# A change to a kernel

A Trainium2 kernel in Tile. Each change is traced through the code before it is run; then its result is given, and at the end why.

## The inputs

From the reference program:

~~~python
D_MODEL = 2048
BATCH = 1
SEQ = 512
DEPTH = 2
CHUNK = 64
EPS = 1e-6
NEG = -1e30
CONV_K = 4
HD_A = 128
W_A = D_MODEL // 2
H_A = W_A // HD_A
LOOKBACK = 8
BAND = (LOOKBACK + 1) * CHUNK
REL_MAX = 256
H_B = 4
W_B = D_MODEL // 2
HD_B = W_B // H_B
FORGET_BIAS = 3.0
W_C = D_MODEL // 2
N_BLK_C = 8
BLK_C = W_C // N_BLK_C
C_RG = 8.0
HD_D = 128
W_D = D_MODEL // 2
H_D = W_D // HD_D
EV_SIZES = (W_A, W_A, W_A, W_A, W_B, W_B, W_B, W_B, W_B, 2 * H_B)
OD_SIZES = (W_C, W_C, W_D, W_D, W_D, W_D, H_D, H_D)
EV_IN = sum(EV_SIZES)
OD_IN = sum(OD_SIZES)
W_EV = W_A + W_B
W_OD = W_C + W_D
N_EVEN = (DEPTH + 1) // 2
N_ODD = DEPTH // 2
kernel_name = "hybrid_chunkattn_mlstm_rglru_gdn"
_drawn_inputs = setup_inputs
def setup_inputs(seed: int = 0) -> dict:
    key = jax.random.key(seed)
    ks = jax.random.split(key, 24)
    f32 = jnp.float32
    ne, no = N_EVEN, N_ODD
    def nrm(k, shape, scale):
        return scale * jax.random.normal(k, shape, f32)
    x = nrm(ks[0], (BATCH, SEQ, D_MODEL), 1.0)
    ev_norm = 1.0 + nrm(ks[1], (ne, D_MODEL), 0.05)
    ev_w_in = nrm(ks[2], (ne, D_MODEL, EV_IN), D_MODEL ** -0.5)
    ev_if_bias = jnp.concatenate([nrm(ks[3], (ne, H_B), 0.1), FORGET_BIAS + nrm(ks[4], (ne, H_B), 0.5)], axis=-1)
    ev_qn_gain = 1.0 + nrm(ks[5], (ne, HD_A), 0.05)
    ev_kn_gain = 1.0 + nrm(ks[6], (ne, HD_A), 0.05)
    ev_rel_bias = nrm(ks[7], (ne, H_A, 2 * REL_MAX + 1), 0.2)
    ev_w_out = nrm(ks[8], (ne, W_EV, D_MODEL), W_EV ** -0.5)
    od_norm = 1.0 + nrm(ks[9], (no, D_MODEL), 0.05)
    od_w_in = nrm(ks[10], (no, D_MODEL, OD_IN), D_MODEL ** -0.5)
    od_conv_c_w = nrm(ks[11], (no, CONV_K, W_C), CONV_K ** -0.5)
    od_conv_c_b = nrm(ks[12], (no, W_C), 0.01)
    od_gate_w = nrm(ks[13], (no, N_BLK_C, BLK_C, 2 * BLK_C), BLK_C ** -0.5)
    od_gate_b = nrm(ks[14], (no, 2 * W_C), 0.1)
    a0 = jax.random.uniform(ks[15], (no, W_C), f32, minval=0.9, maxval=0.999)
    sig = a0 ** (1.0 / C_RG)
    od_lambda = jnp.log(sig) - jnp.log1p(-sig)
    od_conv_d_w = nrm(ks[16], (no, CONV_K, 3 * W_D), CONV_K ** -0.5)
    od_a_log = jnp.log(jax.random.uniform(ks[17], (no, H_D), f32, minval=1.0, maxval=16.0))
    u = jax.random.uniform(ks[18], (no, H_D), f32)
    dt = jnp.exp(np.log(0.001) + u * (np.log(0.1) - np.log(0.001)))
    od_dt_bias = dt + jnp.log(-jnp.expm1(-dt))
    od_onorm = 1.0 + nrm(ks[19], (no, HD_D), 0.05)
    od_w_out = nrm(ks[20], (no, W_OD, D_MODEL), W_OD ** -0.5)
    return {"x": x, "ev_norm": ev_norm, "ev_w_in": ev_w_in, "ev_if_bias": ev_if_bias, "ev_qn_gain": ev_qn_gain, "ev_kn_gain": ev_kn_gain, "ev_rel_bias": ev_rel_bias, "ev_w_out": ev_w_out, "od_norm": od_norm, "od_w_in": od_w_in, "od_conv_c_w": od_conv_c_w, "od_conv_c_b": od_conv_c_b, "od_gate_w": od_gate_w, "od_gate_b": od_gate_b, "od_lambda": od_lambda, "od_conv_d_w": od_conv_d_w, "od_a_log": od_a_log, "od_dt_bias": od_dt_bias, "od_onorm": od_onorm, "od_w_out": od_w_out}
def setup_inputs(seed=0):
    import zlib
    import numpy as np
    out = dict(_drawn_inputs(seed))
    spreads = {}
    factors = {'ev_qn_gain': 8.0,
     'ev_kn_gain': 8.0,
     'ev_rel_bias': 6.326,
     'od_conv_c_b': 3.801,
     'od_gate_b': 6.434,
     'od_onorm': 3.581}
    for name, (base, spread) in spreads.items():
        noise = np.random.default_rng([zlib.crc32(name.encode()), seed]).standard_normal(out[name].shape)
        drawn = base * np.exp(spread * noise) if base else spread * noise
        out[name] = jnp.asarray(drawn.astype(out[name].dtype))
    for name, factor in factors.items():
        out[name] = (out[name] * factor).astype(out[name].dtype)
    return out
~~~

## The kernel

This version passes the check below. Parts that the changes do not touch are left out, as marked.

~~~python
from collections import deque
from contextlib import ExitStack
import concourse.bass as bass
import concourse.tile as tile
from concourse import mybir
from concourse.masks import make_identity
F32 = mybir.dt.float32
F32R = mybir.dt.float32r
I32 = mybir.dt.int32
AF = mybir.ActivationFunctionType
ALU = mybir.AluOpType
AX = mybir.AxisListType
PSUM = bass.MemoryType.PSUM
P = 128
# ... lines 15 to 24 stand in the diff
WARM = 11
EPS = 1e-6
NEG = -1e30
C_G0, C_G1, C_IFB, C_GQ, C_GK = 0, 16, 32, 33, 34
C_CW, C_CB, C_GBR, C_GBI, C_LAM = 35, 67, 75, 83, 91
C_DW, C_ALOG, C_DTB, C_ON = 99, 195, 196, 197
# ... lines 31 to 37 stand in the diff
    "sv.n": 300,
    "inv.tp": 12,
    "ml.s": 2, "ml.sum": 2, "ml.den": 4, "ml.pv": 2,
    "at.ss": 4, "at.sc": 5, "at.tr": 3, "at.pv": 7,
    "dk.silu": 5, "dk.tr": 7, "dk.kk": 5,
    "inv.z32": 4, "inv.t32": 2, "inv.z64": 4, "inv.t64": 2,
    "dh.kq": 5, "dh.vt": 1, "dh.first": 4, "dh.ks": 1, "dh.xr": 2, "dh.kv": 2, "dh.ss": 4,
    "lru.x": 2, "lru.g": 9,
}
class Net:
    def __init__(self, ctx, tc, a):
        self.tc, self.nc, self.a = tc, tc.nc, a
        nc = self.nc
        pool = lambda n, b, **k: ctx.enter_context(tc.tile_pool(name=n, bufs=b, **k))
        self.cp = pool("const", 1)
        self.actp = pool("act", 1)
        self.ep = pool("ev", 1)
        self.wp = pool("w", 1)
        self.pp = pool("pp", 4, space=PSUM)
        self.pm = pool("pm", 4, space=PSUM)
        self.dr = pool("dram", 1, space=bass.MemoryType.DRAM)
# ... lines 59 to 64 left out
        nc.scalar.activation(self.ones_r, self.ident, AF.Copy, bias=1.0, scale=0.0)
        self.ones = self.ones_r.bitcast(F32)
        self.zeros_r = self.cp.tile([P, P], F32R, name="zeros_r")
        nc.scalar.activation(self.zeros_r, self.ident, AF.Copy, scale=0.0)
        self.epsc = {}
        ps = self.psum("warm")
        for _ in range(WARM):
            nc.tensor.matmul(ps[:, :P], self.ident, self.ident, start=True, stop=True)
# ... lines 73 to 80 stand in the diff
    def col(self, c, n=1):
        return self.cst[:, c : c + n]
    def bias_col(self, v):
        if v not in self.epsc:
            t = self.cp.tile([P, 1], F32, name=self.uid("bc"))
# ... lines 86 to 88 left out
    def psum(self, label="pm"):
        return self.pm.tile([P, S], F32, tag="pm", name=self.uid(label.replace(".", "_") + "_"))
    def tmp(self, dtype=F32):
        return self.ep.tile([P, S], dtype, tag="tmp", name=self.uid("tmp"), bufs=TMPS)
    def ev(self, dtype=F32):
        return self.ep.tile([P, S + 4], dtype, tag="ev", name=self.uid("ev"), bufs=EVS)[:, :S]
    def ev2(self, dtype=F32):
        t = self.slot(dtype)
        return t[:, 0], t[:, 1]
    def small(self, n, w, tag="sm", bufs=8):
        return self.mp.tile([P, w], F32, tag=tag, name=self.uid(tag), bufs=bufs)[:n]
    def slot(self, dtype=F32):
# ... lines 101 to 143 stand in the diff
        for u in range(n):
            while self.ndma < min(n, u + 5 + AHEAD):
                self.load(self.ndma)
                self.ndma += 1
            while self.nsplit < min(n, u + 1 + AHEAD):
                self.split_weights(self.nsplit)
                self.nsplit += 1
# ... lines 151 to 161 stand in the diff
            ps, (h, l) = s["ps"], s.pop(k0)
            for j in range(KW):
                k = k0 + j
                x = self.x[s["act"], k]
                xh, xl = x[:, 0], x[:, 1]
                nc.tensor.matmul(ps, h[:, j, :], xh, start=k == 0, stop=False)
                nc.tensor.matmul(ps, h[:, j, :], xl, start=False, stop=False)
                nc.tensor.matmul(ps, l[:, j, :], xh, start=False, stop=k == KT - 1)
                if j == KW - 1 and k0 + KW == KT:
                    s["done"](ps)
# ... lines 172 to 183 stand in the diff
            s["ps"] = self.psum("gates")
            nc.tensor.matmul(s["ps"], self.zeros_r, self.x[s["act"], 0][:, 0], start=True, stop=False)
        ps = s["ps"]
        for j in range(KW):
            k = k0 + j
            nc.tensor.matmul(ps[32 * j : 32 * j + 32], s["g"][:, 32 * k : 32 * k + 32], self.raw.pop((s["act"], k)), start=False, stop=False)
        if k0 + KW == KT:
            nc.tensor.matmul(ps, self.zeros_r, self.x[s["act"], 0][:, 0], start=False, stop=True)
            s["done"](ps)
        self.tick()
    def unit_tok(self, s, k):
        nc = self.nc
        if k == 0:
            s["ps"] = [self.pp.tile([P, S], F32, tag="pp", name=self.uid("pp")) for _ in range(4)]
        h, l = [w.rearrange("p k f -> p (k f)") for w in s.pop(k)]
        x = self.x[s["act"], k]
        for b, ps in enumerate(s["ps"]):
            xh, xl = x[:, 0, b * P : b * P + P], x[:, 1, b * P : b * P + P]
            nc.tensor.matmul(ps, xh, h, start=k == 0, stop=False)
            nc.tensor.matmul(ps, xh, l, start=False, stop=False)
            nc.tensor.matmul(ps, xl, h, start=False, stop=k == KT - 1)
            if k == KT - 1:
                s["done"](b, ps)
            if b % 2:
                self.tick()
    def tick(self):
        while len(self.active) < self.nact and self.jobs:
            self.active.append(self.jobs.popleft())
        for g in list(self.active):
            if next(g, self) is self:
                self.active.remove(g)
# ... lines 215 to 227 stand in the diff
        def done(ps):
            nc = self.nc
            t = self.ep.tile([P, S + 4], F32, tag="ev", name=self.uid("cv"), bufs=EVS)
            nc.gpsimd.memset(t[:, 0:3], 0.0)
            nc.vector.tensor_tensor(t[:, 3 : S + 3], ps, self.rb, ALU.mult)
            self.t[key] = t
        return done
    def evict_tok(self, keys, rc):
        v = []
        def done(b, ps):
            nc = self.nc
            if b % 2 == 0:
                done.h = self.slot(F32R)
            h, l = done.h[:, b % 2], self.ev(F32R)
            r = self.rcol[:, rc + b : rc + b + 1]
            nc.scalar.activation(h, ps, AF.Copy, scale=r)
            nc.vector.scalar_tensor_tensor(l, ps, r, h.bitcast(F32), ALU.mult, ALU.subtract)
            v.append((h, l))
            if b == 3:
                for k in keys:
                    self.t[k] = v
        return done
    def weighted(self, op, v, f, p):
        for j, (i, c, q) in enumerate(((0, 0, 0), (1, 0, P), (2, 0, 2 * P), (2, 2 * P, 2 * P))):
            vt = [t[:, f : f + P] for t in v[j]]
            self.product(op[:, q:], vt, [t[:, c : c + S - q] for t in p[i]], start=j == 0, stop=j == 3)
    def keep(self, key):
# ... lines 255 to 260 stand in the diff
    def take(self, *keys):
        while any(k not in self.t for k in keys):
            yield
        r = [self.t.pop(k) for k in keys]
        return r if len(r) > 1 else r[0]
    def split(self, act, k, src, gain=None):
# ... lines 267 to 272 stand in the diff
            nc.scalar.activation(h, src, AF.Copy)
            nc.vector.tensor_tensor(l, src, h.bitcast(F32), ALU.subtract)
        else:
            nc.scalar.activation(h, src, AF.Copy, scale=gain)
            nc.vector.scalar_tensor_tensor(l, src, gain, h.bitcast(F32), ALU.mult, ALU.subtract)
    def rsqrt(self, ps, scale, eps, newton=True, out=None):
        nc = self.nc
        y = self.tmp()
        nc.scalar.activation(y, ps, AF.Ln, bias=self.bias_col(eps), scale=scale)
        nc.scalar.activation(y, y, AF.Exp, scale=-0.5)
        if newton:
            x = self.tmp()
            nc.vector.tensor_scalar(x, ps, scale, eps, ALU.mult, ALU.add)
# ... lines 286 to 289 left out
            nc.vector.tensor_tensor(y if out is None else out, y, x, ALU.mult)
# ... lines 291 to 293 left out
    def parts(self, src, w=S):
        h, l = self.ev(F32R)[:, :w], self.ev(F32R)[:, :w]
        self.nc.scalar.activation(h, src, AF.Copy)
        yield from self.wait("parts")
        self.nc.vector.tensor_tensor(l, src, h.bitcast(F32), ALU.subtract)
        return h, l
    def product(self, out, a, b, start=True, stop=True):
        mm = self.nc.tensor.matmul
        mm(out, a[0], b[0], start=start, stop=False)
        mm(out, a[0], b[1], start=False, stop=False)
        mm(out, a[1], b[0], start=False, stop=stop)
# ... lines 305 to 311 left out
        ps = self.psum(label)
        nc.tensor.matmul(ps, self.ones_r, h, start=True, stop=False)
        nc.tensor.matmul(ps, self.ones_r, l, start=False, stop=True)
# ... lines 315 to 321 left out
        for _ in range(3):
# ... lines 323 to 329 left out
        ps = self.psum("row")
        nc.tensor.matmul(ps, self.ones, acc, start=True, stop=True)
# ... lines 332 to 337 left out
        nc.scalar.activation(e, u, AF.Exp, scale=-1.0)
# ... lines 339 to 346 left out
    def gate_rows(self, ps):
        nc = self.nc
        g = self.ev()[:32]
        nc.vector.tensor_tensor(g, ps[:32], self.rb[:32], ALU.mult)
        for i in (32, 64, 96):
            l = self.tmp()[:32]
            nc.vector.tensor_tensor(l, ps[i : i + 32], self.rb[i : i + 32], ALU.mult)
            nc.vector.tensor_tensor(g, g, l, ALU.add)
        return g
    def silu2(self, t):
        nc = self.nc
        th = self.tmp()
        nc.scalar.activation(th, t, AF.Tanh, scale=0.5)
# ... lines 360 to 368 left out
    def triangle(self, low, base=0):
        t = self.cp.tile([P, P], F32, name=self.uid("tri"))
# ... lines 371 to 373 left out
    def layer0(self):
        nc, a = self.nc, self.a
        self.nact = 3
        self.phase = ExitStack()
        self.mp = self.phase.enter_context(self.tc.tile_pool(name="m0", bufs=1))
        self.rb = self.cp.tile([P, S], F32, name="rb")
# ... lines 380 to 389 stand in the diff
                nc.sync.dma_start(raw[k], a["xT"][:, k, :])
                w_too = k in (0, 3, 4, 5, 6, 7, 9, 11)
                if w_too:
                    self.load(self.ndma)
                    self.ndma += 1
                self.split("x0", k, raw[k], self.col(C_G0 + k))
                if w_too:
                    self.split_weights(self.nsplit)
                    self.nsplit += 1
        for k in range(KT):
            q = self.tmp() if k else self.acc
# ... lines 401 to 417 stand in the diff
        specs = [(a["wo0"][m], "y0", self.residual0(m)) for m in range(KT)]
        self.tiles(specs[:GROUP0], GROUP0)
        self.tiles(specs[GROUP0:])
    def start0(self):
# ... lines 422 to 425 left out
        ps = self.psum("rcol")
        for b in range(4):
            nc.tensor.transpose(ps[:, b : b + 1], self.rb[:1, b * P : b * P + P], self.ident[:1, :1])
# ... lines 429 to 439 left out
        nc.vector.tensor_scalar(self.onh, self.col(C_ON), 0.5, None, ALU.mult)
    def residual0(self, m):
        def done(ps):
            nc = self.nc
            r = self.ev()
            nc.gpsimd.dma_start(r, self.a["xT"][:, m, :])
            nc.vector.tensor_tensor(r, r, ps, ALU.add)
            nc.gpsimd.dma_start(self.x1d[m], r)
            self.t["x1", m] = r
            if m == 0:
                nc.scalar.activation(self.acc, r, AF.Square)
            else:
                q = self.tmp()
                nc.scalar.activation(q, r, AF.Square)
                nc.gpsimd.tensor_tensor(self.acc, self.acc, q, ALU.add)
        return done
    def mlstm_gates(self, g):
        nc = self.nc
        nc.vector.tensor_scalar(g, g, self.cst[:32, C_IFB : C_IFB + 1], None, ALU.add)
        lf = self.ev()
# ... lines 460 to 463 left out
        nc.vector.scalar_tensor_tensor(lf[:4], lf[:4], 0.0, l1p, ALU.min, ALU.subtract)
        one = self.tmp()
        nc.vector.memset(one[:4], 1.0)
        b = self.ev()[:4]
        nc.vector.tensor_tensor_scan(b, one[:4], lf[:4], 0.0, ALU.mult, ALU.add)
        c = self.ev()[:4]
        nc.vector.tensor_tensor(c, g[:4], b, ALU.subtract)
        mt = self.slot()[:4]
# ... lines 472 to 474 left out
        nc.scalar.activation(mt[:, 1], b, AF.Exp, scale=-1.0)
        self.rows0 = self.dr.tile([4, 2, S], F32, name="rows0")
# ... lines 477 to 481 left out
        self.ccol = self.mp.tile([P, 16], F32, name="ccol")
        nc.vector.tensor_copy(self.ccol, cp[:, :16])
# ... lines 484 to 490 stand in the diff
        for t in k2:
            kp.append((yield from self.parts(t)))
        mb = self.tmp()
        nc.sync.dma_start(mb, self.rows0[h, 0].partition_broadcast(P))
# ... lines 495 to 501 stand in the diff
            nc.scalar.activation(pk[:, off[j] : off[j] + P], md[:, j * P : j * P + P], AF.Exp, bias=b, scale=-1.0)
            if j < 3:
                nc.scalar.activation(pk[:, off[j] + P : off[j] + S - j * P], mb[:, j * P + P :], AF.Exp, bias=b, scale=-1.0)
        q2 = yield from self.take((h, "q0"), (h, "q1"))
        qp = []
        for t in q2:
            qp.append((yield from self.parts(t)))
        yield from self.wait("ml.s")
        for j in range(4):
# ... lines 511 to 521 stand in the diff
        sm = self.tmp()
        nc.gpsimd.tensor_copy(sm[:, :P], pk[:, :P])
        nc.gpsimd.tensor_tensor(sm[:, P:], pk[:, P:S], pk[:, off[1] : off[1] + 384], ALU.add)
        nc.gpsimd.tensor_tensor(sm[:, 2 * P :], sm[:, 2 * P :], pk[:, off[2] : off[2] + 256], ALU.add)
        nc.gpsimd.tensor_tensor(sm[:, 3 * P :], sm[:, 3 * P :], pk[:, off[3] : off[3] + 128], ALU.add)
# ... lines 527 to 532 stand in the diff
        den = yield from self.part_sum(sm, "ml.den")
        rd = self.ev()
        nc.scalar.activation(rd, den, AF.Abs)
# ... lines 536 to 539 left out
        for i in range(2):
            yield from self.wait("ml.pv")
            ps = self.psum("ml.pv")
            self.weighted(ps, v, (h % 2) * 256 + i * P, pp)
            hb = self.ev()
            nc.vector.tensor_tensor(hb, rd, ps, ALU.mult)
            o = yield from self.take((h, f"o{i}"))
            t = self.tmp()
            nc.scalar.activation(t, o, AF.Tanh, scale=0.5)
            nc.vector.scalar_tensor_tensor(hb, t, 1.0, hb, ALU.add, ALU.mult)
            z = yield from self.take((h, f"z{i}"))
# ... lines 551 to 557 stand in the diff
        nc.sync.dma_start(bt, self.a["biasT"][h])
        nc.gpsimd.memset(bt[:64, 448:], NEG)
        gains = self.small(P, 2)
        nc.vector.tensor_scalar(gains[:, 0:1], self.col(C_GK), -1.0 / 256, None, ALU.mult)
        nc.vector.tensor_scalar(gains[:, 1:2], self.col(C_GQ), -(128.0 ** -0.5) / 256, None, ALU.mult)
        qk, ps = [], []
        for n in "kq":
            qk.append((yield from self.take((h, n))))
            sq = self.tmp()
            nc.scalar.activation(sq, qk[-1], AF.Square)
            ps.append((yield from self.part_sum(sq, "at.ss")))
        ys = [self.ev(), self.ev()]
        for y, p in zip(ys, ps):
            nc.scalar.activation(y, p, AF.Ln, bias=self.bias_col(EPS), scale=1.0 / 128)
        for y in ys:
            nc.scalar.activation(y, y, AF.Exp, scale=-0.5)
        xs = [self.tmp(), self.tmp()]
        for x, y in zip(xs, ys):
            nc.scalar.activation(x, y, AF.Square)
        yield from self.wait("rsqrt")
        for i, (x, y, p, t) in enumerate(zip(xs, ys, ps, qk)):
            nc.vector.scalar_tensor_tensor(x, p, 128 * EPS, x, ALU.add, ALU.mult)
            nc.vector.scalar_tensor_tensor(y, x, -384.0, y, ALU.add, ALU.mult)
            nc.vector.scalar_tensor_tensor(t, t, gains[:, i : i + 1], y, ALU.mult, ALU.mult)
            yield
            qk[i] = (t, *(yield from self.parts(t)))
# ... lines 584 to 590 stand in the diff
            ps = self.psum("at.sc")
            qb, kb = [t[:, b * P : b * P + P] for t in qn], [t[:, :n] for t in kn]
            if n > P:
                self.product(ps[:, :n], qb[1:], kb[1:])
            else:
                nc.tensor.matmul(ps[:, :n], qb[0], kb[0], start=True, stop=True)
            s = pq[:, offq[b] : offq[b] + n]
            nc.vector.tensor_tensor_reduce(s, ps[:, :n], bt[:, S - n :], 1.0, -3.0e38, ALU.add, ALU.max, mx[:, 0, b : b + 1])
# ... lines 599 to 603 left out
        yield from self.wait("at.tr")
        pp = [self.ev2(F32R), self.ev2(F32R), (self.ev(F32R), self.ev(F32R))]
        nc.scalar.activation(pp[2][0][:, 256:384], self.ident, AF.Copy, scale=0.0)
        nc.vector.tensor_scalar(pp[2][1][:, 256:384], self.ident, 0.0, None, ALU.mult)
        for j in (3, 2, 1, 0):
            n = S - j * P
            ps = self.psum("at.tr")
            for b in range(3, j - 1, -1):
                nc.tensor.transpose(ps[:, (b - j) * P : (b - j) * P + P], pq[:, offq[b] + j * P : offq[b] + j * P + P], self.ident)
            c = 384 * (j == 3)
            ph, pl = [t[:, c : c + n] for t in pp[min(j, 2)]]
            nc.scalar.activation(ph, ps[:, :n], AF.Copy)
            yield
            nc.vector.tensor_tensor(pl, ps[:, :n], ph.bitcast(F32), ALU.subtract)
        yield from self.wait("at.pv")
        v = yield from self.take((h, "va"))
        op = self.psum("at.pv")
        self.weighted(op, v, (h % 4) * P, pp)
# ... lines 622 to 628 stand in the diff
        self.ktd = self.dr.tile([8, P, S], F32, name="ktd")
        self.kfd = self.dr.tile([8, P, S], F32, name="kfd")
        self.ud = self.dr.tile([8, P, S], F32, name="ud")
        self.xd = self.dr.tile([P, 32, 32], F32, name="xd")
        specs = [(a["wg1"], "x1", self.keep("g1"))]
        w = iter(range(48))
        add = lambda key, f: specs.append((a["wi1"][next(w)], "x1", f(key)))
        for h in range(8):
            add((h, "k"), self.evict_pad)
        for n in range(4):
            add((n, "x"), self.evict_pad)
            add((n, "zc"), self.evict)
        for h in range(8):
            add((h, "q"), self.evict_pad)
            add((h, "v"), self.evict_pad)
            add((h, "z"), self.evict)
        for n in range(4, 8):
            add((n, "x"), self.evict_pad)
            add((n, "zc"), self.evict)
        self.tiles(specs[:3], 3)
        self.tiles(specs[3:])
# ... lines 650 to 658 left out
        specs = [(a["wo1"][m], "y1", self.residual1(m)) for m in range(KT)]
        self.tiles(specs[:3], 3)
        self.tiles(specs[3:])
    def start1(self):
# ... lines 663 to 665 left out
        self.mp = self.phase.enter_context(self.tc.tile_pool(name="m1", bufs=1))
        self.nact = 4
        self.cols = self.mp.tile([P, 4, 4, 8], F32, name="dcols")
# ... lines 669 to 674 left out
    def residual1(self, m):
        def done(ps):
            nc = self.nc
            r = self.ev()
            nc.gpsimd.dma_start(r, self.x1d[m])
            nc.vector.tensor_tensor(r, r, ps, ALU.add)
            nc.scalar.dma_start(self.a["out"][m], r)
# ... lines 682 to 714 left out
        nc.scalar.activation(gb, gb, AF.Tanh, scale=0.5)
# ... lines 716 to 718 left out
        ps = self.psum("gate1")
# ... lines 720 to 755 left out
        ps = self.psum("dk.tr")
# ... lines 757 to 781 left out
        ps = self.psum("dk.kk")
# ... lines 783 to 788 left out
    def solve(self):
# ... lines 790 to 793 left out
        for b in range(4):
            for h in range(8):
                src = self.ud[h, 32 * b : 32 * b + 32].rearrange("s (c t) -> c s t", c=4)[:, :, 32 * b : 32 * b + 32]
# ... lines 797 to 800 left out
        for s in range(30, -1, -1):
            n = 31 - s
            tt = t.rearrange("p a b -> p (a b)")[:, : n * n].rearrange("p (a b) -> p a b", a=n)
# ... lines 804 to 814 left out
    def inverse(self, h):
# ... lines 816 to 823 left out
        for b in range(4):
            src = self.xd[32 * b + 4 * h : 32 * b + 4 * h + 4].rearrange("c s t -> s c t")
# ... lines 826 to 830 left out
        for w, pairs in ((32, (0, 64)), (64, (0,))):
# ... lines 832 to 852 left out
    def delta_head(self, h):
        nc, mp = self.nc, self.mp
# ... lines 855 to 873 left out
        nc.scalar.activation(qs, q, AF.Square, scale=0.128)
        yield from self.silu2(v)
        yield from self.wait("dh.kq")
        ps = self.psum("dh.kq")
# ... lines 878 to 882 left out
        ps = self.psum("dh.vt")
# ... lines 884 to 890 left out
        yield from self.wait("dh.first")
        op = self.psum("dh.o")
        st = None
        for c in range(4):
# ... lines 895 to 907 left out
            if c < 3:
                ps = self.psum("dh.kv")
                nc.tensor.matmul(ps[:, :P], cs(kd, c), vn, start=True, stop=True)
                s2 = self.small(P, P, "r", 6)
                if c:
                    nc.vector.scalar_tensor_tensor(s2, st, ed[:, c * P + P - 1 : c * P + P], ps[:, :P], ALU.mult, ALU.add)
                else:
                    nc.vector.tensor_copy(s2, ps[:, :P])
                st = s2
# ... lines 917 to 919 left out
        self.heads += 1
# ... lines 921 to 923 left out
        nc.scalar.activation(o, op, AF.Copy)
        yield
        nc.vector.tensor_tensor(qs, qs, sq, ALU.add)
        ps = yield from self.part_sum(qs, "dh.ss")
        r = yield from self.rsqrt(ps, 1.0 / 128, 512 * EPS * EPS, False)
# ... lines 929 to 940 stand in the diff
        yield from self.wait("lru.x")
        xp = yield from self.parts(x)
        nc.vector.tensor_tensor(gp[1], gw, gp[0].bitcast(F32), ALU.subtract)
        yield from self.wait("lru.g")
        r, i = self.psum("lru.r"), self.psum("lru.i")
        self.product(r, [t[:, :P] for t in gp], xp)
        self.product(i, [t[:, P:] for t in gp], xp)
        la, ti = self.ev(), self.ev()
        nc.scalar.activation(la, r, AF.Tanh, bias=self.hgb[:, n : n + 1], scale=0.5)
        nc.scalar.activation(ti, i, AF.Tanh, bias=self.hgb[:, 8 + n : 9 + n], scale=0.5)
# ... lines 951 to 953 left out
        th, d = self.tmp(), ti
        nc.scalar.activation(th, la, AF.Tanh)
        nc.scalar.activation(d, la, AF.Exp, scale=2.0)
# ... lines 957 to 960 left out
        nc.scalar.activation(d, d, AF.Sqrt, scale=-1.0 / 16)
        yield
        nc.vector.tensor_tensor(x, x, d, ALU.mult)
# ... lines 964 to 970 stand in the diff
    n = Net(ctx, tc, a)
    n.layer0()
# ... lines 973 to 976 left out
def host(inp):
    import numpy as np
    g = {k: np.asarray(v)[0] for k, v in inp.items()}
    d = {}
    d["xT"] = np.ascontiguousarray(g["x"].T.reshape(KT, P, S).transpose(1, 0, 2))
    def tiles(w, cols):
        t = w.reshape(KT, P, -1)
        return np.ascontiguousarray(np.stack([t[:, :, c : c + P].transpose(1, 0, 2) for c in cols]))
    def gate(w, where):
        t = np.zeros((P, KT, 32), np.float32)
# ... lines 987 to 1003 stand in the diff
    d["wg0"] = gate(w0, [(gt + i, i) for i in range(4)] + [(gt + 4 + i, 4 + i) for i in range(4)])
    wo = g["ev_w_out"].reshape(KT, P, KT, P)[Y0_ORDER]
    d["wo0"] = np.ascontiguousarray(wo.transpose(2, 1, 0, 3))
    u, p = np.arange(S)[None, :], np.arange(P)[:, None]
    d["biasT"] = np.ascontiguousarray(g["ev_rel_bias"][:, np.clip(384 + p - u, -256, 256) + 256])
    cst = np.zeros((P, C_N), np.float32)
    cst[:, C_G0 : C_G0 + 16] = g["ev_norm"].reshape(KT, P).T
    cst[:, C_G1 : C_G1 + 16] = g["od_norm"].reshape(KT, P).T
# ... lines 1012 to 1017 left out
    cols = [kd + P * h for h in range(8)]
    for n in range(4):
        cols += [xc + P * n, zc + P * n]
    for h in range(8):
        cols += [qd + P * h, vd + P * h, zd + P * h]
    for n in range(4, 8):
        cols += [xc + P * n, zc + P * n]
    d["wi1"] = tiles(w1, cols)
    d["wg1"] = gate(w1, [(ap + i, i) for i in range(8)] + [(bp + i, 8 + i) for i in range(8)])
    wo = g["od_w_out"].reshape(KT, P, KT, P)[Y1_ORDER]
    d["wo1"] = np.ascontiguousarray(wo.transpose(2, 1, 0, 3))
    d["gw"] = np.ascontiguousarray(g["od_gate_w"])
    tap = lambda w: w.reshape(4, -1, P).transpose(2, 1, 0).reshape(P, -1)
    blk = lambda v: v.reshape(-1, P).T
# ... lines 1032 to 1040 left out
    return d
def kernel(**inputs):
    import numpy as _np
# ... lines 1044 to 1050 stand in the diff
    aps["out"] = nc.dram_tensor("out_0", (KT, P, S), F32, kind="ExternalOutput").ap()
    with tile.TileContext(nc) as tc:
        with ExitStack() as ctx:
# ... lines 1054 to 1056 left out
    return _np.ascontiguousarray(y.reshape(KT * P, S).T)[None]
~~~

## The check

Each version is built for the chip and then run in the instruction-level simulator with its race detector on. The run must end, and the outputs must be finite and agree with the reference within bounds. A version can fail by a data race, a semaphore race, a deadlock, NaN or inf, wrong values, a read of memory that it has not written, or a refusal by the build. The simulator fills memory that was never written with NaN and refuses most reads of bytes that still belong to an earlier tile. Tile gives a tile its slot at its first write; tiles of one tag take their slots in the order in which the code first writes them, while other ready work may be reordered; a deadlock over slots is found when the kernel is built. The race detector takes semaphore waits and drains, with what follows from them, as order. Queue order serves between TensorE's matmuls and transposes, except in the row-tile case below; on another engine it does not order a compute instruction's write after an earlier compute instruction's read, whatever the distance. It also counts as data races, when nothing orders them, two engines on one PSUM bank and 32-partition quadrant, reads included; two matmuls from different row tiles of one tiling mode into one bank and quadrant; and two Pool instructions in which different Q7 cores both read or both write the same 16 partitions, the cores being counted from each operand's start partition. A wait on an engine's compute instruction covers its earlier compute instructions. Most reads of SBUF or PSUM bytes last written under another tensor's name are refused, padding included.

## Change 1, to the kernel above

~~~diff
--- before.py
+++ after.py
@@ -15,10 +15,12 @@
 S = 512
 KT = 16
 KW = 4
-SLOTS = 28
-EVS = 28
-TMPS = 6
-RAWS = 4
+SLOTS = 34
+EVS = 20
+TMPS = 5
+RAWS = 7
+SP = 4
+H = S // 2
 AHEAD = 5
 LEAD = 3
 GROUP0 = 4
@@ -31,7 +33,20 @@
 C_N = 198
 Y0_ORDER = [8 + i for i in range(8)] + list(range(8))
 Y1_ORDER = list(range(4)) + [8 + i for i in range(8)] + list(range(4, 8))
-ATTN_ORDER = [(s[0], int(s[1])) for s in "k0 q0 v0 z0 k1 q1 z1 k2 q2 z2 k3 q3 z3 k4 q4 v4 z4 k5 q5 z5 k6 q6 z6 k7 q7 z7".split()]
+FIRST0 = [(0, n) for n in ("k0", "k1", "q0", "q1")] + [(1, "k0"), (1, "k1")]
+STREAM0 = []
+for _h in range(4):
+    if _h:
+        STREAM0 += [("p", [(_h, "k0"), (_h, "k1")])] * (_h > 1) + [("p", [(_h, "q0"), (_h, "q1")])]
+    if _h % 2 == 0:
+        STREAM0.append(("v", "v", _h // 2, (_h, _h + 1)))
+    STREAM0 += [("p", [(_h, "o0"), (_h, "z0")]), ("p", [(_h, "o1"), (_h, "z1")])]
+for _s in "k0q0 v0 z0k1 q1z1 k2q2 z2k3 q3z3 k4q4 v4 z4k5 q5z5 k6q6 z6k7 q7z7".split():
+    _h = int(_s[1])
+    if _s[0] == "v":
+        STREAM0.append(("v", "va", 2 + _h // 4, range(_h, _h + 4)))
+    else:
+        STREAM0.append(("p", [(_h, _s[0]), (int(_s[3]), _s[2])]))
 LAG = {
     "row0": 29, "row1": 6, "rcol": 8, "gate0": 10, "gate1": 12, "gate.lf": 4, "parts": 1, "silu": 3, "rsqrt": 3,
     "conv": 2, "gam": 8, "sv": 8,
@@ -73,8 +88,11 @@
         self.x1d = self.dr.tile([KT, P, S], F32, name="x1d")
         self.units, self.ndma, self.nsplit = [], 0, 0
         self.jobs, self.active = deque(), []
-        self.t, self.x, self.raw = {}, {}, {}
-        self.heads = 0
+        self.t, self.x, self.raw, self.full, self.xt = {}, {}, {}, {}, {}
+        self.yd = self.dr.tile([KT, P, S], F32, name="yd")
+        self.spilt = set()
+        self.heads = self.mheads = 0
+        self.paired = {"x0"}
     def uid(self, s):
         self.n += 1
         return f"{s}{self.n}"
@@ -101,43 +119,82 @@
         return self.actp.tile([P, 2, S], dtype, tag="act", name=self.uid("act"), bufs=SLOTS)
     def tiles(self, specs, group=1):
         for i in range(0, len(specs), group):
-            part = [dict(w=w, act=act, done=done, i=j) for j, (w, act, done) in enumerate(specs[i : i + group])]
+            part = [dict(kind="g" if w.shape[2] < P else "w", w=w, act=act, done=done, i=j) for j, (w, act, done) in enumerate(specs[i : i + group])]
             for k0 in range(0, KT, KW):
                 for s in part:
                     self.units.append((s, k0))
     def tiles_tok(self, w, act, done):
-        s = dict(w=w, act=act, done=done, i=0)
+        s = dict(kind="t", w=w, act=act, done=done, i=0)
         for k in range(KT):
             self.units.append((s, k))
+    def pairs(self, specs):
+        for ws, wd, act, done in specs:
+            s = dict(kind="s", ws=ws, w=wd, act=act, done=done)
+            for f in ("1", "6", "7", "5", "2", "3", (0, 0), (0, 4), "4", (1, 0), (1, 4)):
+                self.units.append((s, f))
+    def raw_tile(self):
+        return self.wp.tile([P, KW, P], F32, tag="wr", name=self.uid("wr"), bufs=RAWS)
     def load(self, u):
         s, k0 = self.units[u]
-        mw = s["w"].shape[2]
-        if mw < P:
+        kind = s["kind"]
+        for act, k in self.takes(s, k0):
+            if (act, k) in self.spilt:
+                self.spilt.remove((act, k))
+                self.t[act, k] = t = self.ev()
+                self.nc.sync.dma_start(t, self.yd[k])
+        if kind == "g":
             if k0 == 0:
                 s["g"] = self.ev()
                 self.nc.sync.dma_start(s["g"], s["w"].rearrange("p k f -> p (k f)"))
             return
-        w = self.wp.tile([P, KW, P], F32, tag="wr", name=self.uid("wr"), bufs=RAWS)
-        if mw > P:
+        if kind == "s" and isinstance(k0, str):
+            for b in {"1": (0,), "6": (1, 2), "2": (3,)}.get(k0, ()):
+                s["a", b] = w = self.raw_tile()
+                self.nc.sync.dma_start(w, s["ws"][b])
+            return
+        w = s[k0] = self.raw_tile()
+        if kind == "t":
             self.nc.sync.dma_start(w.rearrange("p k f -> p (k f)"), s["w"][:, k0, :])
+        elif kind == "s":
+            self.nc.sync.dma_start(w, s["w"][k0[0], :, k0[1] : k0[1] + KW, :])
         else:
             self.nc.sync.dma_start(w, s["w"][:, k0 : k0 + KW, :])
-        s[k0] = w
+    def form(self, s, f):
+        nc = self.nc
+        sub = lambda o, x, y: nc.gpsimd.tensor_tensor(o, x, y, ALU.subtract)
+        if f == "6":
+            nc.gpsimd.tensor_tensor(s["a", 1], s["a", 1], s["a", 2], ALU.add)
+            sub(s["a", 0], s["a", 1], s["a", 0])
+        elif f == "7":
+            s["s3"] = self.raw_tile()
+            sub(s["s3"], s["a", 2], s["a", 0])
+            return s["s3"]
+        elif f == "3":
+            sub(s["a", 0], s["a", 3], s["a", 0])
+        return s["a", {"1": 0, "6": 0, "5": 1, "2": 3, "3": 0, "4": 2}[f]]
     def split_weights(self, u):
         nc = self.nc
         s, k0 = self.units[u]
-        if s["w"].shape[2] < P:
+        if s["kind"] == "g":
             if k0 == 0:
                 g = s["g"].rearrange("p (k f) -> p k f", k=KT)
                 gain = self.col(C_G0 if s["act"] == "x0" else C_G1, KT)
                 nc.vector.tensor_tensor(g, g, gain.unsqueeze(2).broadcast_to([P, KT, 32]), ALU.mult)
             return
-        w = s[k0]
+        w = self.form(s, k0) if isinstance(k0, str) else s[k0]
         t = self.slot(F32R)
         h, l = [t[:, i].rearrange("p (k f) -> p k f", k=KW) for i in range(2)]
         nc.scalar.activation(h, w, AF.Copy)
         nc.vector.tensor_tensor(l, w, h.bitcast(F32), ALU.subtract)
         s[k0] = h, l
+    def takes(self, s, k0):
+        act = s["act"]
+        if s["kind"] == "t":
+            return [(act, k0)]
+        if isinstance(k0, str):
+            return [(act, k) for k in range(2 * SP)]
+        k0 = 2 * SP + k0[1] if s["kind"] == "s" else k0
+        return [(act, k) for k in range(k0, k0 + KW)]
     def run(self):
         nc = self.nc
         n = len(self.units)
@@ -151,11 +208,8 @@
             for v in range(u, min(n, u + 1 + LEAD)):
                 self.operands(*self.units[v], v == u)
             s, k0 = self.units[u]
-            if s["w"].shape[2] > P:
-                self.unit_tok(s, k0)
-                continue
-            if s["w"].shape[2] < P:
-                self.unit_gates(s, k0)
+            if s["kind"] != "w":
+                {"t": self.unit_tok, "g": self.unit_gates, "s": self.unit_pair}[s["kind"]](s, k0)
                 continue
             if k0 == 0:
                 s["ps"] = self.pp.tile([P, S], F32, tag="pp", name=self.uid("pp")) if s["i"] < 4 else self.psum()
@@ -172,12 +226,77 @@
                 if j % 2:
                     self.tick()
     def operands(self, s, k0, now):
-        act = s["act"]
-        for k in range(k0, k0 + (1 if s["w"].shape[2] > P else KW)):
+        for act, k in self.takes(s, k0):
             while now and (act, k) not in self.x and (act, k) not in self.t:
                 self.tick()
             if (act, k) in self.t:
                 self.split(act, k, self.t.pop((act, k)), self.col(C_G1 + k) if act == "x1" else None)
+        if isinstance(k0, str) and s["act"] not in self.xt:
+            if all((s["act"], k) in self.x for k in range(2 * SP)):
+                self.xt[s["act"]] = [self.sums(s["act"], j) for j in range(SP)]
+    def sums(self, act, j):
+        nc = self.nc
+        gain = {"x0": C_G0, "x1": C_G1}.get(act)
+        b1, b2 = self.full.pop((act, 2 * j)), self.full.pop((act, 2 * j + 1))
+        if gain is not None:
+            t = self.tmp()
+            nc.scalar.activation(t, b1, AF.Copy, scale=self.col(gain + 2 * j))
+            b1 = t
+        g = 1.0 if gain is None else self.col(gain + 2 * j + 1)
+        f = self.slot().rearrange("p u (i t) -> p (u i) t", t=H)
+        stt = lambda o, x, y: nc.vector.scalar_tensor_tensor(o, x, g, y, ALU.mult, ALU.subtract)
+        nc.vector.tensor_tensor(f[:, 0], b1[:, H:], b1[:, :H], ALU.subtract)
+        stt(f[:, 1], b2[:, H:], f[:, 0])
+        stt(f[:, 2], b2[:, H:], b1[:, H:])
+        stt(f[:, 3], b2[:, :H], f[:, 1])
+        h, l = [self.slot(F32R).rearrange("p u (i t) -> p (u i) t", t=H) for _ in range(2)]
+        nc.scalar.activation(h, f, AF.Copy)
+        nc.vector.tensor_tensor(l, f, h.bitcast(F32), ALU.subtract)
+        return h, l
+    def unit_pair(self, s, f):
+        nc = self.nc
+        act = s["act"]
+        if f in ("1", "7"):
+            s["a" if f == "1" else "b"] = self.pp.tile([P, S], F32, tag="pp", name=self.uid("pp"))
+        h, l = s.pop(f)
+        mm = lambda o, x, y, start=False: nc.tensor.matmul(o, x, y, start=start, stop=True, skip_group_check=True)
+        if isinstance(f, str):
+            ps = s["b" if f in "754" else "a"]
+            out = ps[:, H:] if f in "653" else ps[:, :H]
+            for j in range(SP):
+                if f in "123":
+                    x = self.x[act, 2 * j + (f != "1")]
+                    c = H * (f == "3")
+                    xh, xl = [x[:, i, c : c + H] for i in range(2)]
+                else:
+                    xh, xl = [t[:, "5674".index(f)] for t in self.xt[act][j]]
+                mm(out, h[:, j, :], xh, j == 0 and f in "17")
+                mm(out, h[:, j, :], xl)
+                mm(out, l[:, j, :], xh)
+            if f in "65":
+                e = s["e" + f] = self.ep.tile([P, S], F32, tag="ee", name=self.uid("ee"), bufs=2)
+                nc.scalar.activation(e, ps, AF.Copy)
+            if f == "3":
+                e16, e75 = s["e6"], s["e5"]
+                add = lambda o, x, y: nc.gpsimd.tensor_tensor(o, x, y, ALU.add)
+                add(e75[:, H:], e16[:, :H], e75[:, H:])
+                add(e16[:, :H], e16[:, :H], e16[:, H:])
+                add(e16[:, H:], e16[:, :H], e75[:, :H])
+            self.tick()
+            return
+        row, k0 = f
+        ps = s["ab"[row]]
+        for j in range(KW):
+            x = self.x[act, 2 * SP + k0 + j]
+            xh, xl = x[:, 0], x[:, 1]
+            last = j == KW - 1 and 2 * SP + k0 + KW == KT
+            mm(ps, h[:, j, :], xh)
+            mm(ps, h[:, j, :], xl)
+            mm(ps, l[:, j, :], xh)
+            if last:
+                s["done"][row](ps, (s["e6"] if row else s["e5"], row))
+            if j % 2:
+                self.tick()
     def unit_gates(self, s, k0):
         nc = self.nc
         if k0 == 0:
@@ -215,13 +334,26 @@
     def drain(self):
         while self.active or self.jobs:
             self.tick()
-    def evict(self, key, scale=None):
-        def done(ps):
+    def scaled(self, t, ps, add, scale=1.0):
+        nc = self.nc
+        tt = nc.vector.tensor_tensor
+        if add is None or not add[1]:
+            c = S if add is None else H
+            if scale == 1.0:
+                tt(t[:, :c], ps[:, :c], self.rb[:, :c], ALU.mult)
+            else:
+                nc.vector.scalar_tensor_tensor(t[:, :c], ps[:, :c], scale, self.rb[:, :c], ALU.mult, ALU.mult)
+        if add is not None:
+            c = 0 if add[1] else H
+            tt(t[:, c:], ps[:, c:], add[0][:, c:], ALU.add)
+            if scale == 1.0:
+                tt(t[:, c:], t[:, c:], self.rb[:, c:], ALU.mult)
+            else:
+                nc.vector.scalar_tensor_tensor(t[:, c:], t[:, c:], scale, self.rb[:, c:], ALU.mult, ALU.mult)
+    def evict(self, key, scale=1.0):
+        def done(ps, add=None):
             t = self.ev()
-            if scale is None:
-                self.nc.vector.tensor_tensor(t, ps, self.rb, ALU.mult)
-            else:
-                self.nc.vector.scalar_tensor_tensor(t, ps, scale, self.rb, ALU.mult, ALU.mult)
+            self.scaled(t, ps, add, scale)
             self.t[key] = t
         return done
     def evict_pad(self, key):
@@ -255,6 +387,13 @@
         def done(ps):
             self.t[key] = ps
         return done
+    def put(self, act, k, t):
+        first = next(u for u, (s, _) in enumerate(self.units) if s["act"] == act)
+        if self.ndma < first:
+            self.nc.gpsimd.dma_start(self.yd[k], t)
+            self.spilt.add((act, k))
+        else:
+            self.t[act, k] = t
     def wait(self, n):
         for _ in range(LAG[n] if isinstance(n, str) else n):
             yield
@@ -267,6 +406,8 @@
         nc = self.nc
         if act[0] == "x":
             self.raw[act, k] = src
+        if k < 2 * SP and act in self.paired:
+            self.full[act, k] = src
         t = self.x[act, k] = self.slot(F32R)
         h, l = t[:, 0], t[:, 1]
         if gain is None:
@@ -380,10 +521,9 @@
         self.acc = self.cp.tile([P, S], F32, name="acc")
         self.tri = self.triangle(-NEG)
         gates = [(a["wg0"], "x0", self.keep("g0"))]
-        w = iter(range(56))
-        spec = lambda h, n: (a["wi0"][next(w)], "x0", self.evict((h, n), 1.0 / 16 if n[0] == "q" and len(n) > 1 else None))
-        first = [spec(0, n) for n in ("k0", "k1", "q0", "q1")] + [spec(1, "k0")]
-        self.tiles(first + gates, 6)
+        ev = lambda h, n: self.evict((h, n), 1.0 / 16 if n[0] == "q" and len(n) > 1 else 1.0)
+        first = [(a["wi0"][i], "x0", ev(*n)) for i, n in enumerate(FIRST0)]
+        self.tiles(first + gates, len(FIRST0) + 1)
         raw = [self.ev() for _ in range(KT)]
         with self.tc.manual_schedule(engines={mybir.EngineType.SP}):
             for k in range(KT):
@@ -401,17 +541,14 @@
             nc.gpsimd.tensor_tensor(q, raw[k], raw[k], ALU.mult)
             if k:
                 nc.gpsimd.tensor_tensor(self.acc, self.acc, q, ALU.add)
-        for h in range(4):
-            if h:
-                self.tiles([spec(h, n) for n in ("k0", "k1", "q0", "q1")[h == 1 :]])
-            if h % 2 == 0:
-                self.tiles_tok(a["wv"][h // 2], "x0", self.evict_tok([(h, "v"), (h + 1, "v")], 4))
-            self.tiles([spec(h, n) for n in ("o0", "z0", "o1", "z1")])
-        for n, h in ATTN_ORDER:
-            if n == "v":
-                self.tiles_tok(a["wv"][2 + h // 4], "x0", self.evict_tok([(g, "va") for g in range(h, h + 4)], 0))
+        n = 0
+        for b in STREAM0:
+            if b[0] == "v":
+                keys = [(g, b[1]) for g in b[3]]
+                self.tiles_tok(a["wv"][b[2]], "x0", self.evict_tok(keys, 4 if b[1] == "v" else 0))
             else:
-                self.tiles([spec(h, n)])
+                self.pairs([(a["ws0"][n], a["wd0"][n], "x0", [ev(*t) for t in b[1]])])
+                n += 1
         self.jobs += [self.start0()]
         self.jobs += [self.mlstm_head(h) for h in range(4)]
         self.jobs += [self.attn_head(h) for h in range(8)]
@@ -484,7 +621,7 @@
         self.t["gates0"] = True
     def mlstm_head(self, h):
         nc, mp = self.nc, self.mp
-        while "gates0" not in self.t:
+        while "gates0" not in self.t or self.mheads < h:
             yield
         k2 = yield from self.take((h, "k0"), (h, "k1"))
         kp = []
@@ -495,7 +632,7 @@
         md = self.tmp()
         nc.gpsimd.tensor_tensor(self.c4(md), self.c4(mb), self.mask_bc(self.tri), ALU.add)
         off = [0, 512, 896, 1280]
-        pk = mp.tile([P, 1408], F32, tag="pk", name=self.uid("pk"), bufs=2)
+        pk = mp.tile([P, 1408], F32, tag="pk", name=self.uid("pk"), bufs=1)
         nc.gpsimd.memset(pk[:, 1152:1280], 0.0)
         for j in range(4):
             b = self.ccol[:, 4 * j + h : 4 * j + h + 1]
@@ -511,11 +648,8 @@
             n = S - j * P
             ps = self.psum("ml.s")
             for i in range(2):
-                if n > P:
-                    kb, qb = [t[:, j * P : j * P + P] for t in kp[i]], [t[:, j * P :] for t in qp[i]]
-                    self.product(ps[:, :n], kb, qb, start=i == 0, stop=i == 1)
-                else:
-                    nc.tensor.matmul(ps[:, :n], k2[i][:, j * P : j * P + P], q2[i][:, j * P :], start=i == 0, stop=i == 1)
+                kb, qb = [t[:, j * P : j * P + P] for t in kp[i]], [t[:, j * P :] for t in qp[i]]
+                self.product(ps[:, :n], kb, qb, start=i == 0, stop=i == 1)
             w = pk[:, off[j] : off[j] + n]
             nc.vector.tensor_tensor(w, w, ps[:, :n], ALU.mult)
             yield
@@ -527,6 +661,7 @@
         pp = []
         for c, n in ((0, 512), (512, 384), (896, 512)):
             pp.append((yield from self.parts(pk[:, c : c + n], n)))
+        self.mheads += 1
         tb = self.tmp()
         nc.sync.dma_start(tb, self.rows0[h, 1].partition_broadcast(P))
         yield from self.wait("ml.sum")
@@ -551,7 +686,7 @@
             z = yield from self.silu2(z)
             yield
             nc.vector.tensor_tensor(hb, hb, z, ALU.mult)
-            self.t["y0", 2 * h + i] = hb
+            self.put("y0", 2 * h + i, hb)
     def attn_head(self, h):
         nc, mp = self.nc, self.mp
         bt = self.ev()
@@ -584,7 +719,7 @@
         kn, qn = qk
         yield from self.wait("at.sc")
         offq = [0, 128, 384, 768]
-        pq = mp.tile([P, 1280], F32, tag="pk", name=self.uid("pq"), bufs=2)
+        pq = mp.tile([P, 1280], F32, tag="pk", name=self.uid("pq"), bufs=1)
         mx = mp.tile([P, 4, 4], F32, tag="mx", name=self.uid("mx"), bufs=2)
         for b in (3, 2, 1, 0):
             n = (b + 1) * P
@@ -622,7 +757,7 @@
         z = yield from self.take((h, "z"))
         z = yield from self.silu2(z)
         nc.vector.tensor_tensor(z, z, op, ALU.mult)
-        self.t["y0", 8 + h] = z
+        self.put("y0", 8 + h, z)
     def layer1(self):
         nc, a = self.nc, self.a
         self.rows1 = self.dr.tile([8, S], F32, name="rows1")
@@ -929,12 +1064,12 @@
         nc.vector.scalar_tensor_tensor(o, o, self.onh, r, ALU.mult, ALU.mult)
         z = yield from self.silu2((yield from self.take((h, "z"))))
         nc.vector.tensor_tensor(o, o, z, ALU.mult)
-        self.t["y1", 4 + h] = o
+        self.put("y1", 4 + h, o)
     def lru_block(self, n):
         nc = self.nc
         cv = yield from self.take((n, "x"))
-        gw = self.mp.tile([P, 256], F32, tag="gw", name=self.uid("gw"), bufs=2)
-        gp = [self.mp.tile([P, 256], F32R, tag=t, name=self.uid(t), bufs=2) for t in ("gh", "gl")]
+        gw = self.mp.tile([P, 256], F32, tag="gw", name=self.uid("gw"), bufs=1)
+        gp = [self.mp.tile([P, 256], F32R, tag=t, name=self.uid(t), bufs=1) for t in ("gh", "gl")]
         nc.sync.dma_start(gw, self.a["gw"][n])
         x = yield from self.conv(cv, C_CW + 4 * n, self.col(C_CB + n))
         nc.scalar.activation(gp[0], gw, AF.Copy)
@@ -964,7 +1099,7 @@
         nc.vector.tensor_tensor_scan(x, la, x, 0.0, ALU.mult, ALU.add)
         z = yield from self.silu2((yield from self.take((n, "zc"))))
         nc.vector.tensor_tensor(z, z, x, ALU.mult)
-        self.t["y1", n if n < 4 else 8 + n] = z
+        self.put("y1", n if n < 4 else 8 + n, z)
 def net(ctx, tc, a):
     E = mybir.EngineType
     ctx.enter_context(tc.manual_schedule(engines={E.PE, E.DVE, E.Activation, E.Pool}))
@@ -987,17 +1122,20 @@
         for col, at in where:
             t[:, :, at] = w[:, col].reshape(KT, P).T
         return t
+    def paired(w, two):
+        t = w.reshape(KT, P, -1)
+        b = [[t[j : 2 * SP : 2, :, c : c + P].transpose(1, 0, 2) for j in range(2)] for c in two]
+        d = [t[2 * SP :, :, c : c + P].transpose(1, 0, 2) for c in two]
+        return np.stack([b[0][0], b[1][0], b[1][1], b[0][1]]), np.stack(d)
     w0 = g["ev_w_in"]
     qa, ka, va, za, qb, kb, vb, ob, zb, gt = [1024 * i for i in range(10)]
-    cols = []
-    for h in range(4):
-        f = 256 * h
-        kq = [kb + f, kb + f + P, qb + f, qb + f + P]
-        cols += kq if h != 1 else kq[1:]
-        if h == 0:
-            cols.append(kb + 256)
-        cols += [ob + f, zb + f, ob + f + P, zb + f + P]
-    cols += [dict(k=ka, q=qa, z=za)[n] + P * h for n, h in ATTN_ORDER if n != "v"]
+    def at(h, n):
+        if len(n) == 1:
+            return dict(q=qa, k=ka, z=za)[n] + P * h
+        return dict(k=kb, q=qb, o=ob, z=zb)[n[0]] + 256 * h + P * int(n[1])
+    both = [paired(w0, [at(*t) for t in b[1]]) for b in STREAM0 if b[0] == "p"]
+    d["ws0"], d["wd0"] = [np.ascontiguousarray(np.stack(t)) for t in zip(*both)]
+    cols = [at(*t) for t in FIRST0]
     wt = w0.reshape(KT, P, -1).transpose(1, 0, 2)
     d["wv"] = np.ascontiguousarray(np.stack([wt[:, :, c : c + 512] for c in (vb, vb + 512, va, va + 512)]))
     d["wi0"] = tiles(w0, cols)
@@ -1044,7 +1182,7 @@
     import concourse.bacc as _bacc
     from concourse.bass_utils import run_bass_kernel_spmd as _run
     arrays = host(inputs)
-    nc = _bacc.Bacc("TRN2", target_bir_lowering=False, num_devices=1)
+    nc = _bacc.Bacc("TRN2", target_bir_lowering=False, num_devices=1, dynamic_dma_scratch_size=4096)
     aps = {}
     for name, v in arrays.items():
         aps[name] = nc.dram_tensor(f"in_{name}", v.shape, mybir.dt.from_np(v.dtype), kind="ExternalInput").ap()
~~~

### Trace

1. Hunks in order.
 - Constants: `act` slots 28→34, `ev` 28→20, `tmp` 6→5, `wr` 4→7; new `SP`, `H`, `FIRST0`, `STREAM0`.
 - `__init__`: DRAM tile `yd`, `spilt`, `mheads`, `paired`.
 - `pairs`, `load`, `form`, `split_weights`, `takes`: 11 units per pair of output tiles; `wr` tiles combined on Pool.
 - `operands`, `sums`, `unit_pair`: token-half combinations in `act` slots; two `pp` banks; tag `ee`, 2 buffers.
 - `scaled`, `evict`: adds the `ee` tile, for row 0 its right half, for row 1 all of it.
 - `put`: spill to `yd`.
 - `split`: keeps `full`.
 - `layer0`: first group is 6 tiles plus gates, then the stream.
 - `mlstm_head`, `attn_head`: tag `pk` 2→1, ordered by `mheads`; an fp32 branch removed.
 - `lru_block`: `gw`, `gh`, `gl` 2→1.
 - `host`: `ws0`, `wd0`. `kernel`: DMA scratch 4096.

2. Weight algebra. `np.stack([b[0][0], b[1][0], b[1][1], b[0][1]])` gives a0=A11, a1=A21, a2=A22, a3=A12. Form "6" makes a1=A21+A22=S1 and a0=S1−A11=S2. "7" makes A22−S2=A11−A21=S3. "5" returns a1=S1, "2" A12, "3" A12−S2=S4, "4" A22. The split of "1" reads a0 before "6" overwrites it, in code order, and Tile tracks that write after read.

3. Activation algebra. `sums` gives f0=B12−B11=T1, f1=B22−T1=T2, f2=B22−B12=T3, f3=B21−T2, the negated T4. `"5674".index(f)` selects T1, T2, T3, −T4. The gain is applied to b1 by the Activation copy and to b2 through `g`, matching the split tiles.

4. Sums in PSUM. Bank a: left P1, right P6. `e6` copies [P1|P6]. Bank b: left P7, right P5; `e5` copies [P7|P5]. Then a left gains P2 and a right gains P3. Pool makes e5 right = P1+P5, then e6 left = P1+P6, then e6 right = P1+P6+P7. Row 0: left P1+P2, right P6+P3+P1+P5. Row 1: left P7−P4+P1+P6, right P5+P1+P6+P7. All four are Winograd's outputs. The dense k tiles 8..15 are added to the full width before the evictions.

5. Do the written-bits agree? `mm(out, h[:, j, :], xh, j == 0 and f in "17")` starts only at the first matmul of each bank. The Trainium skill's PSUM page says that start clears the bits of the whole bank over the written quadrants, so the right half then overwrites at its first matmul and later writes add. A second start would have lost the left half; "6" and "5" have none. The Activation copies read between groups, and that page says that hardware allows a synchronised read of a partial sum. Every operand covers 128 partitions, so there are no differing row tiles.

6. Host shapes. `t[j : 2*SP : 2]` yields k=0,2,4,6 or 1,3,5,7, each [128,4,128] after the transpose; x tiles `2*j` and `2*j+1` match. `wd0[n]` is [2,128,8,128]; `s["w"][k0[0], :, k0[1]:k0[1]+KW, :]` fits it. Column order and dones both come from `b[1]` of STREAM0. "z0k1" parses to (0,"z"),(1,"k"). Head 1 omits its k pair, which stands in FIRST0. Attention q has length 1 and gets no 1/16.

7. `wr` slots. Loads lead splits by 4 units. Number a pair's units 0..10. At s3's first write (split 2, loads through 6), live are a0,a1,a2,a3,d00,s3: 6. Load 7: a0..a3,d00,d04: 6. Load 9: a0,a2,a3,d00,d04,d10: 6. Load 12, the next pair: a2,d10,d14 and three new: 6. Token units ahead of a pair: three of them plus a0,a1,a2: 6. Seven suffice.

8. `act` slots. Steady state: x0 16, xt 8, weights for units u..u+5 6: 30. V high parts add 2, and an attention `pp` adds 2: 34, exactly the pool. Could mlstm V and attention V overlap? Head 3 last uses v before it takes o1; `va` comes a whole pair and 16 token units later. The second `va` comes about 47 ticks after q3, and head 3 needs about 35. At the change to y0, x0 tiles 0..7 are dead after "3": 16+6+4. During `sums`: 16+6+8+1, plus `mt` 1.

9. `ev` slots, beginning. `full` holds raws 0..7 until `sums`, emitted at u=41 (first pair unit is 44, LEAD 3). At unit k0=12 of the first group: 8+4 raws, gate weights 1, evictions 6: 19. Later, while head 0 makes its k and q parts, the peak is 8 raws + 2 + the parts, 19. The removal of the fp32 branch frees k2 and q2 once split. This fits 20 narrowly.

10. `ev` slots, end of the stream. Loads of y0 run 10 units ahead, splits 3 ahead, so about 8 reloaded tiles are live. At first−6: head 6 holds about 8, head 7 about 2, reloads 8: 18. At first−2, four have been split and four more load while head 7 gains q: about 19. z7 follows after head 6 has dropped `bt`, k and q. Tight; no count printed exceeds 20.

11. Spill. Can a tile be spilt after its load passed? `if self.ndma < first` stores only before the loader reaches that act, and `load` fetches every spilt tile of `takes`; later ones go to `self.t`. `yd` is a Tile DRAM tile, so write, reload and the y1 reuse are ordered. `layer0` has no `run`, while its jobs and its y0 units are both queued there, so the y0 `next(...)` finds a unit. The call sequence for layer 1 is left out.

12. PSUM `pm`, beginning. Warm, tiles 4 and 5, gates: 4 buffers; `row` takes warm's slot and rcol follows once it is read. Is `rb` written before the first eviction? A k group has 13 ticks, so the first done comes after 39; row0 waits 29 and rsqrt 3. It closes.

13. `pk` with one buffer. mlstm heads are ordered by `mheads`, raised after the last parts of pk. For attention, head 1 finishes its pq about 30 ticks after q1; head 2's q comes about 20 ticks after q1 and its pq first write near 38. No overlap in code order. mlstm 3 is past pk well before attention q0.

14. `ee`: e5 dies at (0,4), e6 at (1,4); the next pair's e6 comes after both. Pool works only on SBUF here, all operands from partition 0, so each core keeps its own partitions; Tile orders the in-place chain.

15. `gw`, `gh`, `gl` with one buffer. From gp's write to the product is about 12 ticks; successive x tiles are 16 ticks apart. The layer 1 job order is left out, so a backlog of two blocks cannot be excluded.

16. Space in bytes per partition: +24576 −16640 −2048 +6144 +4096 = 16128. Layer 0 subtracts 5632: 10496. Layer 1 subtracts 3072: 13056. The scratch falls from 16384 to 4096, freeing 12288. Layer 1 grows by 768 net; the total cannot be formed.

17. Weighing. The arithmetic, written-bits, formats and orders all close. What remains is slot pressure: `ev` at 20, `act` at exactly 34, `tmp` at 5 and the lru tags; none is shown to overrun. The riskiest new access is the reuse of one bank by two half-width products, closed by `j == 0 and f in "17"`. The forecast is a pass, with a slot deadlock as the main residual risk.

Verdict before the run: it passes the check (chance of passing: 77 in 100).

### Result

The version passed the check. It also gave the right result on a Trainium2 chip.

## Why change 1 passed

A near version deadlocked:

~~~text
DeadlockException: Deadlock detected!
Tile pk238_1272 (needed by I-1273, InstMemset from kernel.py::643) is waiting for a slot of tag 'pk' of pool 'm0' (bufs=1); all of that tag's slots are held by pk178_1012.
If the tiles on a line above must be live at the same time, raise bufs= for their tag or give some of them another tag.
  line 1197, in kernel: with tile.TileContext(nc) as tc:
~~~

From that version to this one (the hunks that bear on the fault; 5 others are left out):

~~~diff
--- before.py
+++ after.py
@@ -666,8 +659,8 @@
         nc.gpsimd.tensor_tensor(sm[:, 2 * P :], sm[:, 2 * P :], pk[:, off[2] : off[2] + 256], ALU.add)
         nc.gpsimd.tensor_tensor(sm[:, 3 * P :], sm[:, 3 * P :], pk[:, off[3] : off[3] + 128], ALU.add)
-        self.mheads += 1
         pp = []
         for c, n in ((0, 512), (512, 384), (896, 512)):
             pp.append((yield from self.parts(pk[:, c : c + n], n)))
+        self.mheads += 1
         tb = self.tmp()
         nc.sync.dma_start(tb, self.rows0[h, 1].partition_broadcast(P))
~~~

The single `pk` buffer is the place where it could most easily break. A head's `nc.gpsimd.memset(pk[:, 1152:1280], 0.0)` is the new tile's first write and needs the slot. With the engine queues in manual order here, a reader of the old `pk` that stands behind work waiting for this write would deadlock, so every reader should precede it in the code. Here `self.mheads += 1` stands after the loop of `self.parts(pk[:, c : c + n], n)`, and the next head is held by `self.mheads < h`.

The near version raised `mheads` before that loop. Each `parts` call yields once. If the next head's keys are ready, it spends two yields on them and writes its `pk` one tick before the last `parts` subtraction of the old tile. The message names such a pair: the memset of `pk238_1272` waits for the slot of `pk178_1012`, in pool `m0`, `bufs=1`. Both names carry the mlstm prefix; attention uses `pq`.

The cycle likely closes through the queues in manual order. The new head's `Exp` writes wait for the same slot as the blocked memset, and later Activation copies stand behind them. Vector subtractions that need those copies precede the old tile's last read. The message prints only the slot wait, not these links. That tiles of one tag are first written in code order, and that slot deadlocks are found at build, comes from the checker's description.

The trace in hindsight. The forecast was right. Step 13 decided it: "raised after the last parts of pk" is the protecting line.

Step 8 is false in "about 47 ticks after q3". From q3's eviction there are 6 ticks left in its pair, 15 in the k4/q4 pair and 30 before v4's last unit: at least 51, which leaves more margin.

Step 10 is false in "run 10 units ahead": `u + 5 + AHEAD` is an exclusive bound, so the last load is 9 ahead. The reloads that it counts at first−6 and at first−2 therefore come one unit later each.

Step 1 is false in "ordered by `mheads`" for `attn_head`: the counter holds back only the mlstm heads, and the attention heads share `pk` by timing alone.

The tick estimates in steps 8 and 13 and the live-tile counts in step 10 rest partly on left-out lines, and step 15 left the layer 1 backlog open. The pass settles that `ev`, `act`, `tmp`, `pk` and the lru tags do not deadlock, and that the space in step 16 fits.

To carry over. When a tag shared by successive generator jobs goes down to one buffer, check that the counter that admits the next job is raised after the last traced read of the old tile, yields inside helper calls included.
